# A change to a kernel

A Trainium2 kernel in Tile for eight cores. Each change is traced through the code before it is run; then its result is given, and at the end why.

## The inputs

From the reference program:

~~~python
D_MODEL = 1024
BATCH = 1
SEQ = 256
DEPTH = 1
EPS = 1e-6
PLE_DIM = 256
ATTN_HEADS = 16
HEAD_DIM = 64
ATTN_WIDTH = ATTN_HEADS * HEAD_DIM
MOBA_BLOCK = 256
MOBA_TOPK = 3
Q_CHUNK = 32
SSM_INNER = 2 * D_MODEL
SSM_HEADDIM = 64
SSM_HEADS = SSM_INNER // SSM_HEADDIM
SSM_GROUPS = 4
SSM_STATE = 128
SSM_CONV = 4
SSM_CHUNK = 128
CONV_DIM = SSM_INNER + 2 * SSM_GROUPS * SSM_STATE
DT_MIN = 0.001
DT_MAX = 0.1
D_FF = -(-8 * D_MODEL // (3 * 256)) * 256
IN_SPLITS = (ATTN_WIDTH, ATTN_WIDTH, ATTN_WIDTH, SSM_INNER, CONV_DIM, SSM_HEADS, D_MODEL, D_MODEL)
IN_DIM = sum(IN_SPLITS)
IN_OFFSETS = tuple(np.cumsum(IN_SPLITS)[:-1].tolist())
kernel_name = "hybrid_moba_mamba2_gated_block"
_drawn_inputs = setup_float32
def setup_float32(seed: int = 0) -> dict:
    key = jax.random.key(0)
    ks = jax.random.split(key, 24)
    f32 = jnp.float32
    def normal(k, shape, scale):
        return jax.random.normal(k, shape, f32) * scale
    def gain(k, shape):
        return 1.0 + 0.02 * jax.random.normal(k, shape, f32)
    dt0 = jnp.exp(jax.random.uniform(ks[9], (DEPTH, SSM_HEADS), f32, math.log(DT_MIN), math.log(DT_MAX)))
    return {
        "x": normal(ks[0], (BATCH, SEQ, D_MODEL), 1.0),
        "p": normal(ks[1], (DEPTH, BATCH, SEQ, PLE_DIM), 1.0),
        "ln1_g": gain(ks[2], (DEPTH, D_MODEL)),
        "w_in": normal(ks[3], (DEPTH, D_MODEL, IN_DIM), D_MODEL ** -0.5),
        "q_norm_g": gain(ks[4], (DEPTH, HEAD_DIM)),
        "k_norm_g": gain(ks[5], (DEPTH, HEAD_DIM)),
        "w_o_attn": normal(ks[6], (DEPTH, ATTN_WIDTH, D_MODEL), ATTN_WIDTH ** -0.5),
        "conv_w": normal(ks[7], (DEPTH, SSM_CONV, CONV_DIM), SSM_CONV ** -0.5),
        "conv_b": normal(ks[8], (DEPTH, CONV_DIM), 0.02),
        "dt_bias": dt0 + jnp.log(-jnp.expm1(-dt0)),
        "a_log": jnp.log(jax.random.uniform(ks[10], (DEPTH, SSM_HEADS), f32, 1.0, 16.0)),
        "d_skip": gain(ks[11], (DEPTH, SSM_HEADS)),
        "ssm_norm_g": gain(ks[12], (DEPTH, SSM_INNER)),
        "w_o_ssm": normal(ks[13], (DEPTH, SSM_INNER, D_MODEL), SSM_INNER ** -0.5),
        "w_out": normal(ks[14], (DEPTH, D_MODEL, D_MODEL), D_MODEL ** -0.5),
        "ln2_g": gain(ks[15], (DEPTH, D_MODEL)),
        "w_gate_up": normal(ks[16], (DEPTH, D_MODEL, 2 * D_FF), D_MODEL ** -0.5),
        "w_down": normal(ks[17], (DEPTH, D_FF, D_MODEL), D_FF ** -0.5),
        "ln3_g": gain(ks[18], (DEPTH, D_MODEL)),
        "w_ple_gate": normal(ks[19], (DEPTH, D_MODEL, D_MODEL), D_MODEL ** -0.5),
        "w_ple_proj": normal(ks[20], (DEPTH, PLE_DIM, D_MODEL), PLE_DIM ** -0.5),
    }
def setup_float32(seed=0):
    import zlib
    import numpy as np
    out = dict(_drawn_inputs(seed))
    spreads = {}
    factors = {'ln1_g': 3.549,
     'q_norm_g': 8.0,
     'k_norm_g': 8.0,
     'conv_b': 4.29,
     'd_skip': 7.98,
     'ssm_norm_g': 6.063,
     'ln2_g': 4.598,
     'ln3_g': 8.0}
    for name, (base, spread) in spreads.items():
        noise = np.random.default_rng([zlib.crc32(name.encode()), seed]).standard_normal(out[name].shape)
        drawn = base * np.exp(spread * noise) if base else spread * noise
        out[name] = __import__('jax').numpy.asarray(drawn.astype(out[name].dtype))
    for name, factor in factors.items():
        out[name] = (out[name] * factor).astype(out[name].dtype)
    return out
def setup_inputs():
    return {k: jnp.asarray(v).astype(jnp.bfloat16) for k, v in setup_float32(0).items()}
~~~

## The kernel

This version passes the check below.

~~~python
import contextlib
import concourse.bass as bass
from concourse import mybir
BF = mybir.dt.bfloat16
FH = mybir.dt.float16
F32 = mybir.dt.float32
AF = mybir.ActivationFunctionType
OP = mybir.AluOpType
AX = mybir.AxisListType
NEG = -1.0e30
EPS = 1e-6
SH = ("core_a", "core_b", "hbm")
def input_shard_spec():
    return {
        "w_o_attn": (None, SH, None),
        "w_o_ssm": (None, SH, None),
        "w_down": (None, SH, None),
        "dt_bias": (None, SH),
        "a_log": (None, SH),
        "d_skip": (None, SH),
        "ssm_norm_g": (None, SH),
    }
def kernel(tc, ins, outs):
    nc = tc.nc
    G = [list(range(8))]
    out = outs[0][0]
    x = ins["x"][0]
    V, S, P, T = nc.vector, nc.scalar, nc.gpsimd, nc.tensor
    D = nc.sync
    pid = D.partition_id()
    with (
        tc.sbuf_pool(name="sb", bufs=1) as pool,
        tc.tile_pool(name="ps", bufs=8, space=bass.MemoryType.PSUM) as pp,
        contextlib.ExitStack() as stk,
    ):
        def sb(shape, dt, name):
            return pool.tile(shape, dt, name=name)
        nps = [0]
        def psum(shape, dt=F32):
            nps[0] += 1
            return pp.tile(shape, dt, name=f"p{nps[0]}", tag="b")
        def bc(ap, axis, n):
            a = ap.unsqueeze(axis)
            shp = list(a.shape)
            shp[axis] = n
            return a.to_broadcast(shp)
        def table(name):
            return S.preload_act_table_set(name)
        def after(later, earlier, kind=mybir.DependencyClass.NoSync):
            li = getattr(later, "ins", later)
            ei = getattr(earlier, "ins", earlier)
            tc.add_manual_dep(li, ei.name, mybir.DependencyInfo(kind, mybir.DependencyReason.DATA), reason="order")
        table("natural_log_exp_and_others")
        xt = sb([128, 2, 1024], BF, "xt")
        xv = x.rearrange("(c p) d -> p c d", p=128)
        for c in range(2):
            S.dma_start(out=xt[:, c, :], in_=xv[:, c, :])
        stg = sb([8, 128], BF, "stg")
        S.dma_start(out=stg[:], in_=ins["ln1_g"][0].rearrange("(a c) -> a c", c=128))
        wi = ins["w_in"][0].rearrange("(k p) n -> p k n", p=128)
        def loadw(name, off, n):
            t = sb([128, 8, n], BF, name)
            D.dma_start(out=t[:], in_=wi[:, :, bass.ds(off, n)])
            return t
        wdt = loadw("wdt", pid * 4 + 8192, 4)
        wx = loadw("wx", pid * 256 + 5120, 256)
        grp = pid // 2
        cst = sb([4, 4, 128], BF, "cst")
        cw = ins["conv_w"][0]
        D.dma_start(out=cst[:, 0:2, :].rearrange("k i c -> k (i c)"), in_=cw[:, bass.ds(pid * 256, 256)])
        D.dma_start(out=cst[:, 2:4, :], in_=cw[:, 2048:3072].rearrange("k (b c) -> k b c", b=2)[:, :, bass.ds(grp * 128, 128)])
        cbr = sb([1, 4, 128], BF, "cbr")
        cb = ins["conv_b"]
        D.dma_start(out=cbr[:, 0:2, :].rearrange("o a b -> o (a b)"), in_=cb[:, bass.ds(pid * 256, 256)])
        D.dma_start(out=cbr[:, 2:4, :], in_=cb[:, 2048:3072].rearrange("k (b c) -> k b c", b=2)[:, :, bass.ds(grp * 128, 128)])
        wq = loadw("wq", pid * 128, 128)
        wk = loadw("wk", pid * 128 + 1024, 128)
        wB = loadw("wB", grp * 128 + 7168, 128)
        wC = loadw("wC", grp * 128 + 7680, 128)
        wz = loadw("wz", pid * 256 + 3072, 256)
        wv = loadw("wv", pid * 128 + 2048, 128)
        wos = sb([128, 2, 1024], BF, "wos")
        D.dma_start(out=wos[:], in_=ins["w_o_ssm"][0].rearrange("(a p) n -> p a n", p=128))
        wg = loadw("wg", pid * 256 + 8224, 256)
        xrow = sb([32, 1024], BF, "xrow")
        D.dma_start(out=xrow[:], in_=x[bass.ds(pid * 32, 32), :])
        prow = sb([32, 256], BF, "prow")
        D.dma_start(out=prow[:], in_=ins["p"][0, 0][bass.ds(pid * 32, 32), :])
        woa = sb([128, 1024], BF, "woa")
        D.dma_start(out=woa[:], in_=ins["w_o_attn"][0])
        wout = sb([128, 8, 1024], BF, "wout")
        wov = ins["w_out"][0].rearrange("(k p) n -> p k n", p=128)
        for q in range(4):
            D.dma_start(out=wout[:, 2 * q:2 * q + 2, :], in_=wov[:, 2 * q:2 * q + 2, :])
        wgu = sb([128, 8, 2, 352], BF, "wgu")
        guv = ins["w_gate_up"][0].rearrange("(k p) (u n) -> p k u n", p=128, u=2)
        for q, u in ((0, 0), (1, 0), (0, 1)):
            D.dma_start(out=wgu[:, 4 * q:4 * q + 4, u, :], in_=guv[:, 4 * q:4 * q + 4, u, bass.ds(pid * 352, 352)])
        idf = sb([128, 128], F32, "idf")
        P.memset(idf[:], 1.0)
        P.affine_select(out=idf[:], in_=idf[:], compare_op=OP.is_equal, fill=0.0, base=0, pattern=[[-1, 128]], channel_multiplier=1)
        row = sb([1, 16], BF, "row")
        P.dma_start(out=row[:, 0:4], in_=ins["a_log"][:])
        P.dma_start(out=row[:, 4:8], in_=ins["dt_bias"][:])
        stq = sb([2, 128], BF, "stq")
        P.dma_start(out=stq[0:1, :].rearrange("o (j d) -> o j d", j=2), in_=bc(ins["q_norm_g"][:], 1, 2))
        P.dma_start(out=stq[1:2, :].rearrange("o (j d) -> o j d", j=2), in_=bc(ins["k_norm_g"][:], 1, 2))
        trih = sb([128, 128], FH, "trih")
        P.memset(trih[:], 1.0)
        P.affine_select(out=trih[:], in_=trih[:], compare_op=OP.is_ge, fill=0.0, base=0, pattern=[[1, 128]], channel_multiplier=-1)
        truh = sb([128, 128], FH, "truh")
        P.memset(truh[:], 1.0)
        P.affine_select(out=truh[:], in_=truh[:], compare_op=OP.is_gt, fill=0.0, base=0, pattern=[[-1, 128]], channel_multiplier=1)
        msQ = sb([128, 128], BF, "msQ")
        P.memset(msQ[:], 0.0)
        P.affine_select(out=msQ[:], in_=msQ[:], compare_op=OP.is_ge, fill=NEG, base=0, pattern=[[-1, 128]], channel_multiplier=1)
        sel = sb([4, 256], BF, "sel")
        P.memset(sel[:], 1.0)
        P.affine_select(out=sel[:], in_=sel[:], compare_op=OP.is_ge, fill=0.0, base=0, pattern=[[1, 256]], channel_multiplier=-64)
        P.affine_select(out=sel[:], in_=sel[:], compare_op=OP.is_ge, fill=0.0, base=63, pattern=[[-1, 256]], channel_multiplier=64)
        dcol = sb([4, 1], BF, "dcol")
        P.dma_start(out=dcol[:], in_=ins["d_skip"][0].unsqueeze(1))
        stg2 = sb([18, 128], BF, "stg2")
        P.dma_start(out=stg2[16:18, :], in_=ins["ssm_norm_g"][0].rearrange("(a c) -> a c", c=128))
        P.dma_start(out=stg2[0:8, :], in_=ins["ln2_g"][0].rearrange("(a c) -> a c", c=128))
        P.dma_start(out=stg2[8:16, :], in_=ins["ln3_g"][0].rearrange("(a c) -> a c", c=128))
        mhalf = sb([128, 1], F32, "mhalf")
        P.memset(mhalf[:], -0.5)
        ES = mybir.EngineType
        stk.enter_context(tc.manual_schedule(engines={ES.PE, ES.Activation, ES.DVE}))
        ones = sb([128, 512], BF, "ones")
        V.memset(ones[:], 1.0)
        eps = sb([128, 1], F32, "eps")
        V.memset(eps[:], EPS)
        half = sb([1, 256], BF, "half")
        V.memset(half[:], 0.5)
        raw = sb([128, 2, 260], FH, "raw")
        V.memset(raw[:, :, 0:3], 0.0)
        blk = sb([128, 128], BF, "blk")
        V.memset(blk[:], 0.0)
        V.memset(blk[0:64, 0:64], 1.0)
        V.memset(blk[64:128, 64:128], 1.0)
        def warm(n):
            pw = psum([128, 512])
            for _ in range(n):
                T.matmul(pw[:], lhsT=ones[:, 0:128], rhs=ones[:], start=True, stop=True)
        def rsqrt(dst, src, n):
            S.activation(dst, src, AF.Ln, scale=1.0 / n, bias=eps[0:dst.shape[0], :])
            S.activation(dst, dst, AF.Exp, scale=-0.5)
        warm(9)
        junk = sb([128, 2, 1024], BF, "junk")
        ssx = [sb([128, 2], F32, f"ssx{c}") for c in range(2)]
        rsx = [sb([128, 1], F32, f"rsx{c}") for c in range(2)]
        def sumsq(c):
            n = 576 if c == 0 else 384
            S.activation(junk[:, c, 0:n], xt[:, c, 0:n], AF.Square, accum_out=ssx[c][:, 0:1])
            V.scalar_tensor_tensor(junk[:, c, n:1024], xt[:, c, n:1024], 1.0, xt[:, c, n:1024], op0=OP.mult, op1=OP.mult, accum_out=ssx[c][:, 1:2])
        def rstd(c):
            V.tensor_tensor(rsx[c][:], ssx[c][:, 0:1], ssx[c][:, 1:2], op=OP.add)
            rsqrt(rsx[c][:], rsx[c][:], 1024)
        idb = sb([128, 128], BF, "idb")
        idh = sb([128, 128], FH, "idh")
        V.tensor_copy(idb[:], idf[:])
        V.tensor_copy(idh[:], idf[:])
        sumsq(0)
        rstd(0)
        prm = sb([128, 8], F32, "prm")
        sumsq(1)
        hT = sb([128, 8, 256], FH, "hT")
        dgr = [sb([128, 128], FH, f"dgr{c}") for c in range(2)]
        pts = []
        def xpose(c):
            for lo, hi in ((0, 4), (4, 5), (5, 8)):
                pt = psum([128, hi - lo, 128])
                pts.append(pt)
                for a in range(lo, hi):
                    T.matmul(pt[:, a - lo, :], lhsT=xt[:, c, 128 * a:128 * a + 128], rhs=dgr[c][:], start=True, stop=True)
        def hmul(c):
            t = slice(128 * c, 128 * c + 128)
            V.tensor_tensor(hT[:, 0:4, t], pts[3 * c][:], bc(prm[:, 0:4], 2, 128), op=OP.mult)
            V.tensor_scalar(hT[:, 4, t], pts[3 * c + 1][:, 0, :], prm[:, 4:5], None, op0=OP.mult)
            for a in range(5, 8):
                S.activation(hT[:, a, t], pts[3 * c + 2][:, a - 5, :], AF.Copy, scale=prm[:, a:a + 1])
        V.tensor_scalar(dgr[0][:], idh[:], rsx[0][:], None, op0=OP.mult)
        xpose(0)
        pst = psum([128, 8], BF)
        T.transpose(pst[:], stg[:], idb[0:8, 0:8])
        rstd(1)
        V.tensor_copy(prm[:], pst[:])
        S.activation(dgr[1][:], idh[:], AF.Copy, scale=rsx[1][:])
        hmul(0)
        xpose(1)
        hmul(1)
        warm(1)
        def projT(dst, w, c0, n=128):
            for k in range(8):
                T.matmul(dst, lhsT=w[:, k, c0:c0 + n], rhs=hT[:, k, :], start=(k == 0), stop=(k == 7))
        pcw = psum([128, 26], BF)
        for i in range(4):
            T.transpose(pcw[:, 4 * i:4 * i + 4], cst[:, i, :], idb[0:4, 0:4])
        T.transpose(pcw[:, 16:18], stq[:], idb[0:2, 0:2])
        for i in range(4):
            T.transpose(pcw[:, 18 + 2 * i:19 + 2 * i], cbr[:, i, :], idb[0:1, 0:1])
        pdt = psum([128, 16])
        T.matmul(pdt[:, 8:16], lhsT=ones[0:1, 0:128], rhs=row[:, 0:8], start=True, stop=True)
        for c in range(2):
            for k in range(8):
                T.matmul(pdt[:, 4 * c:4 * c + 4], lhsT=hT[:, k, 128 * c:128 * c + 128], rhs=wdt[:, k, :], start=(k == 0), stop=False)
            T.matmul(pdt[:, 4 * c:4 * c + 4], lhsT=ones[0:1, 0:128], rhs=row[:, 4:8], start=False, stop=True)
        cwh = sb([128, 26], F32, "cwh")
        V.tensor_scalar(cwh[:, 0:16], pcw[:, 0:16], 0.5, None, op0=OP.mult)
        for i in range(18, 26, 2):
            V.tensor_scalar(cwh[:, i:i + 1], pcw[:, i:i + 1], 0.5, None, op0=OP.mult)
        gq = sb([128, 2], F32, "gq")
        V.tensor_scalar(gq[:, 0:1], pcw[:, 16:17], 0.125, None, op0=OP.mult)
        V.tensor_copy(gq[:, 1:2], pcw[:, 17:18])
        dgt = sb([128, 8, 128], FH, "dgt")
        def dtap(i, e):
            if e is V:
                V.tensor_scalar(dgt[:, i, :], idh[:], cwh[:, 8 + i:9 + i], None, op0=OP.mult)
            else:
                S.activation(dgt[:, i, :], idh[:], AF.Copy, scale=cwh[:, 8 + i:9 + i])
        dtap(0, S)
        dtap(1, S)
        dtap(2, V)
        dtr = sb([128, 16], F32, "dtr")
        V.tensor_copy(dtr[:], pdt[:])
        dtn = sb([128, 8], F32, "dtn")
        V.scalar_tensor_tensor(dtn[:], dtr[:, 0:8], -1.0, dtr[:, 0:8], op0=OP.mult, op1=OP.min)
        eA = sb([128, 4], F32, "eA")
        S.activation(eA[:], dtr[:, 8:12], AF.Exp)
        S.activation(dtn[:], dtn[:], AF.Exp)
        S.activation(dtn[:], dtn[:], AF.Ln, bias=1.0)
        for i in range(3, 8):
            dtap(i, V)
        dts = sb([128, 8], F32, "dts")
        V.scalar_tensor_tensor(dts[:], dtr[:, 0:8], 0.0, dtn[:], op0=OP.max, op1=OP.add)
        av = sb([128, 8], F32, "av")
        V.scalar_tensor_tensor(av[:].rearrange("p (c h) -> p c h", c=2), dts[:].rearrange("p (c h) -> p c h", c=2), -1.0, bc(eA[:], 1, 2), op0=OP.mult, op1=OP.mult)
        V.tensor_scalar(av[:], av[:], -60000.0, None, op0=OP.max)
        ah = sb([128, 8], FH, "ah")
        V.tensor_copy(ah[:], av[:])
        dA = sb([128, 8, 128], FH, "dA")
        for i in range(3, 8):
            P.tensor_scalar(dA[:, i, :], truh[:], av[:, i:i + 1], None, op0=OP.mult)
        def dA_act(i):
            S.activation(dA[:, i, :], truh[:], AF.Copy, scale=av[:, i:i + 1])
        u = [sb([128, 2, 256], F32, f"u{i}") for i in range(2)]
        pcv = []
        def tap0(i):
            S.activation(u[i // 2][:, i % 2, :], pcv[i][:], AF.Identity, scale=cwh[:, 4 * i + 3:4 * i + 4], bias=cwh[:, 18 + 2 * i:19 + 2 * i])
        def taps(i):
            for k in (2, 1, 0):
                d = 3 - k
                o = u[i // 2][:, i % 2, d:256]
                V.scalar_tensor_tensor(o, pcv[i][:, 0:256 - d], cwh[:, 4 * i + k:4 * i + k + 1], o, op0=OP.mult, op1=OP.add)
        for c0 in (0, 128):
            pcv.append(psum([128, 256]))
            projT(pcv[-1][:], wx, c0)
        tap0(0)
        dA_act(0)
        dA_act(1)
        tap0(1)
        dA_act(2)
        pqk = psum([128, 2, 256])
        projT(pqk[:, 0, :], wq, 0)
        projT(pqk[:, 1, :], wk, 0)
        sqk = sb([128, 2, 256], BF, "sqk")
        S.activation(sqk[:], pqk[:], AF.Square)
        pcv.append(psum([128, 256]))
        projT(pcv[2][:], wB, 0)
        pms = psum([128, 2, 256])
        T.matmul(pms[:], lhsT=blk[:], rhs=sqk[:], start=True, stop=True)
        rqk = sb([128, 2, 256], F32, "rqk")
        rsqrt(rqk[:], pms[:], 64)
        table("exp_and_others")
        pcv.append(psum([128, 256]))
        projT(pcv[3][:], wC, 0)
        taps(0)
        taps(1)
        for i in range(2):
            V.tensor_copy(raw[:, i, 3:259], pcv[2 + i][:])
        qk = sb([128, 2, 256], FH, "qk")
        for i in range(2):
            V.scalar_tensor_tensor(qk[:, i, :], pqk[:, i, :], gq[:, i:i + 1], rqk[:, i, :], op0=OP.mult, op1=OP.mult)
        dec = sb([128, 2, 4, 128], BF, "dec")
        pR = []
        def decay(c):
            pR.append(psum([128, 4, 128]))
            for h in range(4):
                T.matmul(pR[c][:, h, :], lhsT=dA[:, 4 * c + h, :], rhs=trih[:], start=True, stop=True)
            S.activation(dec[:, c, :, :], pR[c][:], AF.Exp)
        xc = sb([128, 4, 256], BF, "xc")
        ths = [sb([128, 2, 256], F32, f"th{i}") for i in range(2)]
        def tanh(src, sc, i):
            S.activation(ths[i][:], src, AF.Tanh, scale=sc)
        def glu(src, dst, i):
            V.scalar_tensor_tensor(dst, ths[i][:], 1.0, src, op0=OP.add, op1=OP.mult)
        tanh(u[0][:], 1.0, 0)
        pu = psum([128, 2, 256])
        for i in range(2):
            T.matmul(pu[:, i, :], lhsT=cbr[0:1, 2 + i, :], rhs=half[:], start=(i == 0), stop=False, skip_group_check=True)
            for k in range(4):
                T.matmul(pu[:, i, :], lhsT=dgt[:, 4 * i + k, :], rhs=raw[:, i, k:k + 256], start=False, stop=(k == 3), skip_group_check=True)
        pac = psum([128, 4])
        T.matmul(pac[:], lhsT=truh[:], rhs=ah[:, 0:4], start=True, stop=True)
        pE = psum([128, 276])
        for h in range(4):
            o = 64 * (h % 2)
            T.matmul(pE[o:o + 64, 128 * (h // 2):128 * (h // 2) + 128], lhsT=ah[:, 4 + h:5 + h].to_broadcast([128, 64]), rhs=trih[:], start=True, stop=True)
        for j in range(2):
            T.matmul(pE[:, 256 + j:257 + j], lhsT=sel[:, 128 * j:128 * j + 128], rhs=dcol[:], start=True, stop=True)
        T.matmul(pE[:, 258:276], lhsT=stg2[:], rhs=idb[0:18, 0:18], start=True, stop=True)
        tanh(pu[:], 1.0, 1)
        decay(0)
        pE = psum([128, 280])
        T.matmul(pE[:, 276:280], lhsT=truh[:], rhs=ah[:, 0:4], start=True, stop=True)
        for h in range(4):
            o = 64 * (h % 2)
            T.matmul(pE[o:o + 64, 128 * (h // 2):128 * (h // 2) + 128], lhsT=ah[:, 4 + h:5 + h].to_broadcast([128, 64]), rhs=trih[:], start=True, stop=True)
        for j in range(2):
            T.matmul(pE[:, 256 + j:257 + j], lhsT=sel[:, 128 * j:128 * j + 128], rhs=dcol[:], start=True, stop=True)
        T.matmul(pE[:, 258:276], lhsT=stg2[:], rhs=idb[0:18, 0:18], start=True, stop=True)
        decay(1)
        small = sb([128, 20], F32, "small")
        V.tensor_copy(small[:], pE[:, 256:276])
        dsk, prm2 = small[:, 0:2], small[:, 2:20]
        dtw = sb([128, 4], F32, "dtw")
        S.activation(dtw[:], pE[:, 276:280], AF.Exp)
        glu(u[0][:], xc[:, 0:2, :], 0)
        glu(pu[:], xc[:, 2:4, :], 1)
        V.tensor_tensor(dtw[:], dtw[:], dts[:, 0:4], op=OP.mult)
        dgd = sb([128, 2, 128], BF, "dgd")
        for j in range(2):
            P.tensor_scalar(dgd[:, j, :], idf[:], dsk[:, j:j + 1], None, op0=OP.mult)
        wosg = sb([128, 2, 1024], BF, "wosg")
        pS = [None, None]
        pm = [sb([128, 2, 256], FH, f"pm{h}") for h in range(2)]
        smx = [sb([128, 2], F32, f"smx{h}") for h in range(2)]
        ssm = [sb([128, 2], F32, f"ssm{h}") for h in range(2)]
        dgs = sb([128, 2, 2, 128], FH, "dgs")
        PT = sb([128, 2, 3, 128], FH, "PT")
        att = sb([128, 256], BF, "att")
        def scores(h):
            o = 64 * h
            pS[h] = psum([128, 384])
            for c in range(2):
                n, b0 = 128 * (c + 1), 128 * c
                T.matmul(pS[h][:, b0:b0 + n], lhsT=qk[o:o + 64, 0, 128 * c:128 * c + 128], rhs=qk[o:o + 64, 1, 0:n], start=True, stop=False, skip_group_check=True)
                T.matmul(pS[h][:, b0 + 128 * c:b0 + n], lhsT=idb[:], rhs=msQ[:], start=False, stop=True, skip_group_check=True)
        def softmax(h):
            for c in range(2):
                n, b0 = 128 * (c + 1), 128 * c
                V.tensor_reduce(smx[h][:, c:c + 1], pS[h][:, b0:b0 + n], axis=AX.X, op=OP.max, negate=True)
                S.activation(pm[h][:, c, 0:n], pS[h][:, b0:b0 + n], AF.Exp, bias=smx[h][:, c:c + 1], accum_out=ssm[h][:, c:c + 1])
        def diags(h):
            V.reciprocal(ssm[h][:], ssm[h][:])
            for c in range(2):
                V.tensor_scalar(dgs[:, h, c, :], idh[:], ssm[h][:, c:c + 1], None, op0=OP.mult)
        def probs(h):
            p = psum([128, 3, 128])
            for n, (c, kc) in enumerate(((0, 0), (1, 0), (1, 1))):
                T.matmul(p[:, n, :], lhsT=pm[h][:, c, 128 * kc:128 * kc + 128], rhs=dgs[:, h, c, :], start=True, stop=True)
            S.copy(PT[:, h, :, :], p[:])
        for h in range(2):
            scores(h)
        pxt = psum([128, 2, 256], BF)
        for c in range(2):
            for i in range(2):
                T.transpose(pxt[:, c, 128 * i:128 * i + 128], xc[:, i, 128 * c:128 * c + 128], idb[:])
        pcb = psum([128, 3, 128])
        BT, CT = xc[:, 2, :], xc[:, 3, :]
        for n, (s0, l0) in enumerate(((0, 0), (1, 1), (0, 1))):
            T.matmul(pcb[:, n, :], lhsT=BT[:, 128 * s0:128 * s0 + 128], rhs=CT[:, 128 * l0:128 * l0 + 128], start=True, stop=True)
        pz = psum([128, 2, 256])
        projT(pz[:, 0, :], wz, 0)
        projT(pz[:, 1, :], wz, 128)
        cbs = sb([128, 3, 128], BF, "cbs")
        V.tensor_tensor(cbs[:, 0:2, :], pcb[:, 0:2, :], bc(trih[:], 1, 2), op=OP.mult)
        S.copy(cbs[:, 2, :], pcb[:, 2, :])
        gm = sb([128, 2, 4, 128], BF, "gm")
        for e, c, h0, h1 in ((V, 0, 0, 4), (P, 1, 2, 4), (V, 1, 0, 2)):
            e.tensor_tensor(gm[:, c, h0:h1, :], dec[:, c, h0:h1, :], bc(cbs[:, c, :], 1, h1 - h0), op=OP.mult)
        xdt = sb([128, 2, 4, 64], BF, "xdt")
        V.tensor_tensor(xdt[:].rearrange("p c h d -> p (c h) d"), pxt[:].rearrange("p c (h d) -> p (c h) d", d=64), bc(dts[:], 2, 64), op=OP.mult)
        xdw = sb([128, 4, 64], BF, "xdw")
        V.tensor_tensor(xdw[:], pxt[:, 0, :].rearrange("p (h d) -> p h d", d=64), bc(dtw[:], 2, 64), op=OP.mult)
        softmax(0)
        E1 = sb([128, 2, 128], F32, "E1")
        S.activation(E1[:].rearrange("p a b -> p (a b)"), pE[:, 0:256], AF.Exp)
        tanh(pz[:], 0.5, 0)
        table("natural_log_exp_and_others")
        sz = u[0]
        softmax(1)
        glu(pz[:], sz[:], 0)
        P.tensor_scalar(wosg[:, 1, 512:1024], wos[:, 1, 512:1024], prm2[:, 17:18], None, op0=OP.mult)
        pyo = psum([128, 2, 128])
        pyd = psum([128, 2, 256])
        for j in range(2):
            T.matmul(pyd[:, j, :], lhsT=dgd[:, j, :], rhs=xc[:, j, :], start=(j == 0), stop=False, skip_group_check=True)
        for c in range(2):
            for h in range(4):
                o = 64 * (h % 2)
                T.matmul(pyd[o:o + 64, h // 2, 128 * c:128 * c + 128], lhsT=xdt[:, c, h, :], rhs=gm[:, c, h, :], start=False, stop=True, skip_group_check=True)
        for j in range(2):
            T.matmul(pyo[:, j, :], lhsT=xdw[:, 2 * j:2 * j + 2, :], rhs=cbs[:, 2, :], start=True, stop=True)
        pvv = psum([128, 2, 128])
        for c in range(2):
            for k in range(8):
                T.matmul(pvv[:, c, :], lhsT=hT[:, k, 128 * c:128 * c + 128], rhs=wv[:, k, :], start=(k == 0), stop=(k == 7))
        S.activation(wosg[:, 1, 0:512], wos[:, 1, 0:512], AF.Copy, scale=prm2[:, 17:18])
        yz = sb([128, 2, 256], BF, "yz")
        V.scalar_tensor_tensor(yz[:, :, 0:128], pyd[:, :, 0:128], 0.5, sz[:, :, 0:128], op0=OP.mult, op1=OP.mult)
        y1 = sb([128, 2, 128], F32, "y1")
        V.tensor_tensor(y1[:], pyo[:], E1[:], op=OP.mult)
        V.tensor_tensor(y1[:], y1[:], pyd[:, :, 128:256], op=OP.add)
        V.scalar_tensor_tensor(yz[:, :, 128:256], y1[:], 0.5, sz[:, :, 128:256], op0=OP.mult, op1=OP.mult)
        V.tensor_scalar(wosg[:, 0, :], wos[:, 0, :], prm2[:, 16:17], None, op0=OP.mult)
        vt = sb([128, 2, 128], BF, "vt")
        S.copy(vt[:], pvv[:])
        sg = sb([128, 8, 2, 32], FH, "sg")
        rg = sb([128, 8, 2, 32], FH, "rg")
        gc = sb([128, 2, 256], F32, "gc")
        def exchange(dst, src, **kw):
            with tc.collective(replica_groups=G, shared_outs=[dst], sems=1) as cc:
                inc = cc.remote_dma_broadcast_einops(dst, src, remote_sem=cc.sems[0], **kw)
                trig = cc.last_trigger
                cc.wait_inc(cc.sems[0], inc, acquire=[dst])
            return trig
        sqy = sb([128, 2, 256], BF, "sqy")
        P.tensor_tensor(sqy[:], yz[:], yz[:], op=OP.mult)
        def rowproj(dst, mm, vs, after_b=None):
            for b in range(4):
                po = [psum([128, 2, 256])] if b < 3 else [psum([128, 1, 256]) for _ in range(2)]
                for q in range(2):
                    mm(po[q] if b == 3 else po[0], 0 if b == 3 else q, 2 * b + q)
                for i, t in enumerate(po):
                    w = 2 // len(po)
                    a = 2 * b + i * w
                    (V.tensor_copy if (b, i) in vs else S.copy)(dst[:, :, a:a + w, :].rearrange("p s a t -> p a s t"), t[:].rearrange("p a (s t) -> p a s t", t=32))
                if b == 2 and after_b:
                    after_b()
        sB = sb([128, 8, 9, 32], BF, "sB")
        rB = sb([128, 8, 9, 32], BF, "rB")
        sa = sb([128, 8, 8, 32], BF, "sa")
        ra = sb([128, 8, 8, 32], BF, "ra")
        def mm_b(po, q, a):
            for j in range(2):
                T.matmul(po[:, q, :], lhsT=wosg[:, j, 128 * a:128 * a + 128], rhs=yz[:, j, :], start=(j == 0), stop=(j == 1))
        def mm_a(po, q, a):
            T.matmul(po[:, q, :], lhsT=woa[:, 128 * a:128 * a + 128], rhs=att[:], start=True, stop=True)
        def put_ss():
            pss = psum([128, 256])
            for j in range(2):
                T.matmul(pss[:], lhsT=ones[:, 0:128], rhs=sqy[:, j, :], start=(j == 0), stop=(j == 1))
            V.tensor_copy(sB[:, :, 8, :], pss[:].rearrange("p (s t) -> p s t", t=32))
        flat = "p r a t -> p r (a t)"
        with tc.collective(replica_groups=G, shared_outs=[rB[:], ra[:], rg[:]], sems=3) as cc:
            rowproj(sB, mm_b, ((0, 0), (3, 0)), put_ss)
            incB = cc.remote_dma_broadcast_einops(rB[:].rearrange(flat), sB[:].rearrange(flat), remote_sem=cc.sems[0], rearrange="R p S f -> S p R f")
            for h in range(2):
                diags(h)
                probs(h)
            pg = [psum([128, 256]) for _ in range(2)]
            projT(pg[0][:], wg, 0)
            pat = psum([128, 256])
            for h in range(2):
                o = 64 * h
                T.matmul(pat[o:o + 64, :], lhsT=vt[:, 0, o:o + 64], rhs=PT[:, h, 0:2, :], start=True, stop=False, skip_group_check=True)
                T.matmul(pat[o:o + 64, 128:256], lhsT=vt[:, 1, o:o + 64], rhs=PT[:, h, 2, :], start=False, stop=True, skip_group_check=True)
            S.copy(att[:], pat[:])
            projT(pg[1][:], wg, 128)
            for i in range(2):
                V.tensor_scalar(gc[:, i, :], pg[i][:], -80.0, None, op0=OP.max)
            rowproj(sa, mm_a, ((0, 0), (3, 0), (3, 1)))
            inca = cc.remote_dma_broadcast_einops(ra[:].rearrange(flat), sa[:].rearrange(flat), remote_sem=cc.sems[1], rearrange="R p S f -> S p R f")
            S.activation(gc[:], gc[:], AF.Exp, scale=-1.0)
            S.activation(gc[:], gc[:], AF.Ln, bias=1.0)
            cc.wait_inc(cc.sems[0], incB, acquire=[rB[:]])
            rsg = sb([128, 4, 32], F32, "rsg")
            rbp = rB[:, :, 8, :].rearrange("p (g e) t -> p g e t", e=2)
            V.tensor_tensor(rsg[:], rbp[:, :, 0, :], rbp[:, :, 1, :], op=OP.add)
            S.activation(rsg[:], rsg[:], AF.Ln, scale=1.0 / 512, bias=eps[:])
            rsb = sb([128, 4, 32], BF, "rsb")
            S.activation(rsb[:], rsg[:], AF.Exp, scale=-0.5)
            S.activation(sg[:].rearrange("p s i t -> p i s t"), gc[:].rearrange("p i (s t) -> p i s t", t=32), AF.Exp, scale=-1.0)
            incg = cc.remote_dma_broadcast_einops(rg[:].rearrange(flat), sg[:].rearrange(flat), remote_sem=cc.sems[2], rearrange="R p S f -> S p R f")
            trB = cc.last_trigger
            cc.wait_inc(cc.sems[1], inca, acquire=[ra[:]])
            cc.wait_inc(cc.sems[2], incg, acquire=[rg[:]])
        pxr = psum([128, 8, 32], BF)
        for a in range(8):
            T.transpose(pxr[:, a, :], xrow[:, 128 * a:128 * a + 128], idb[0:32, 0:32])
        x0 = sb([128, 8, 32], F32, "x0")
        V.tensor_copy(x0[:], pxr[:])
        ppr = psum([128, 2, 32], BF)
        for a in range(2):
            T.transpose(ppr[:, a, :], prow[:, 128 * a:128 * a + 128], idb[0:32, 0:32])
        pT = sb([128, 2, 32], BF, "pT")
        V.tensor_copy(pT[:], ppr[:])
        def late(t, dst, src, tr):
            i = D.dma_start(out=dst, in_=src)
            after(i, tr, mybir.DependencyClass.Sync)
        wpg = sb([128, 8, 1024], BF, "wpg")
        wpv = ins["w_ple_gate"][0].rearrange("(k p) n -> p k n", p=128)
        late(wgu, wgu[:, 4:8, 1, :], guv[:, 4:8, 1, bass.ds(pid * 352, 352)], trB)
        wd = sb([128, 3, 1024], BF, "wd")
        dv = ins["w_down"][0]
        late(wd, wd[:, 0:2, :], dv[0:256, :].rearrange("(a p) n -> p a n", p=128), trB)
        late(wd, wd[0:96, 2, :], dv[256:352, :], trB)
        warm(10)
        rn = sb([128, 8, 8, 32], BF, "rn")
        pyb = psum([128, 256])
        for r in range(0, 8, 2):
            V.tensor_tensor(rn[:, r:r + 2, :, :], rB[:, r:r + 2, 0:8, :], rsb[:, r // 2, :].unsqueeze(1).unsqueeze(1).to_broadcast([128, 2, 8, 32]), op=OP.mult)
            for q in range(2):
                T.matmul(pyb[:], lhsT=idb[:], rhs=rn[:, r + q, :, :], start=(r + q == 0), stop=(r + q == 7))
        pya = psum([128, 256])
        for r in range(8):
            T.matmul(pya[:], lhsT=idb[:], rhs=ra[:, r, :, :], start=(r == 0), stop=(r == 7))
        m2 = sb([128, 8, 32], F32, "m2")
        V.tensor_tensor(m2[:].rearrange("p (r i) t -> p r (i t)", i=2), pyb[:].rearrange("p (r f) -> p r f", f=64), rg[:, 4:8, :, :].rearrange("p r i t -> p r (i t)"), op=OP.mult)
        m1 = sb([128, 8, 32], F32, "m1")
        mT = sb([128, 8, 32], BF, "mT")
        for q in range(2):
            h4 = slice(4 * q, 4 * q + 4)
            V.tensor_tensor(m1[:, h4, :].rearrange("p (r i) t -> p r (i t)", i=2), pya[:].rearrange("p (r f) -> p r f", f=64)[:, 2 * q:2 * q + 2, :], rg[:, 2 * q:2 * q + 2, :, :].rearrange("p r i t -> p r (i t)"), op=OP.mult)
            V.tensor_tensor(mT[:, h4, :], m1[:, h4, :], m2[:, h4, :], op=OP.add)
        px1 = psum([128, 8, 32])
        for k in range(8):
            for a in range(8):
                T.matmul(px1[:, a, :], lhsT=wout[:, k, 128 * a:128 * a + 128], rhs=mT[:, k, :], start=(k == 0 and a == 0), stop=(k == 7), skip_group_check=True)
        x1b = sb([128, 8, 32], BF, "x1b")
        V.tensor_tensor(x1b[:], px1[:], x0[:], op=OP.add)
        x1 = sb([128, 8, 32], F32, "x1")
        V.tensor_tensor(x1[:], px1[:], x0[:], op=OP.add)
        xa = sb([128, 8, 8, 32], BF, "xa")
        ra1 = sb([128, 8, 32], F32, "ra1")
        with tc.collective(replica_groups=G, shared_outs=[xa[:], ra1[:]], sems=2) as cc:
            incx = cc.remote_dma_broadcast_einops(xa[:].rearrange(flat), x1b[:].rearrange("p a t -> p (a t)"), remote_sem=cc.sems[0], repeat="R p f -> S p R f")
            sq1 = sb([128, 8, 32], BF, "sq1")
            S.activation(sq1[:], x1[:], AF.Square)
            warm(3)
            ps1 = psum([128, 32])
            for a in range(8):
                T.matmul(ps1[:], lhsT=ones[:, 0:128], rhs=sq1[:, a, :], start=(a == 0), stop=(a == 7))
            r1 = sb([128, 32], F32, "r1")
            rsqrt(r1[:], ps1[:], 1024)
            table("exp_and_others")
            incr = cc.remote_dma_broadcast_einops(ra1[:], r1[:], remote_sem=cc.sems[1], repeat="R p f -> S p R f")
            trH = cc.last_trigger
            cc.wait_inc(cc.sems[0], incx, acquire=[xa[:]])
            cc.wait_inc(cc.sems[1], incr, acquire=[ra1[:]])
        for q in range(4):
            late(wpg, wpg[:, 2 * q:2 * q + 2, :], wpv[:, 2 * q:2 * q + 2, :], trH)
        wpp = sb([128, 2, 1024], BF, "wpp")
        late(wpp, wpp[:], ins["w_ple_proj"][0].rearrange("(k p) n -> p k n", p=128), trH)
        for k in range(8):
            V.tensor_scalar(wgu[:, k, :, :], wgu[:, k, :, :], prm2[:, k:k + 1], None, op0=OP.mult)
        warm(6)
        hid = sb([128, 3, 256], BF, "hid")
        R = ra1[:].rearrange("p r t -> p (r t)")
        def plefold(k):
            V.tensor_scalar(wpg[:, k, :], wpg[:, k, :], prm2[:, 8 + k:9 + k], None, op0=OP.mult)
        for j in range(3):
            n = 128 if j < 2 else 96
            pgu = []
            for u in range(2):
                pgu.append(psum([128, 256]))
                for k in range(8):
                    T.matmul(pgu[u][0:n, :], lhsT=wgu[:, k, u, 128 * j:128 * j + n], rhs=xa[:, :, k, :], start=(k == 0), stop=(k == 7))
            gr = sb([128, 256], F32, f"gr{j}")
            V.tensor_tensor(gr[0:n, :], pgu[0][0:n, :], R[0:n, :], op=OP.mult)
            tg = sb([128, 256], F32, f"tg{j}")
            S.activation(tg[0:n, :], gr[0:n, :], AF.Tanh, scale=0.5)
            V.scalar_tensor_tensor(gr[0:n, :], tg[0:n, :], 1.0, gr[0:n, :], op0=OP.add, op1=OP.mult)
            ur = sb([128, 256], F32, f"ur{j}")
            V.tensor_tensor(ur[0:n, :], pgu[1][0:n, :], R[0:n, :], op=OP.mult)
            V.scalar_tensor_tensor(hid[0:n, j, :], gr[0:n, :], 0.5, ur[0:n, :], op0=OP.mult, op1=OP.mult)
        sD = sb([128, 8, 8, 32], BF, "sD")
        rD = sb([128, 8, 8, 32], BF, "rD")
        pod = [psum([128, 2, 256]) for _ in range(3)] + [psum([128, 1, 256]) for _ in range(2)]
        for js in ((0, 1), (2,)):
            for a in range(8):
                t = pod[a // 2] if a < 6 else pod[a - 3]
                q = a % 2 if a < 6 else 0
                for j in js:
                    n = 128 if j < 2 else 96
                    T.matmul(t[:, q, :], lhsT=wd[0:n, j, 128 * a:128 * a + 128], rhs=hid[0:n, j, :], start=(j == 0 and q == 0), stop=(j == 2), skip_group_check=True)
                if js[0] == 2 and (a % 2 == 1 or a == 6):
                    lo, w = (a - 1, 2) if a < 6 else (a, 1)
                    (V.tensor_copy if a in (1, 6, 7) else S.copy)(sD[:, :, lo:lo + w, :].rearrange("p s a t -> p a s t"), t[:].rearrange("p a (s t) -> p a s t", t=32))
        exchange(rD[:].rearrange(flat), sD[:].rearrange(flat), rearrange="R p S f -> S p R f")
        for k in range(8):
            plefold(k)
        ppj = psum([128, 256])
        for k in range(2):
            for j in range(4):
                T.matmul(ppj[32 * j:32 * j + 32, :], lhsT=pT[:, k, :], rhs=wpp[:, k, 256 * j:256 * j + 256], start=(k == 0), stop=(k == 1), tile_position=(0, 32 * j))
        pj2 = sb([128, 256], F32, "pj2")
        V.tensor_scalar(pj2[:], ppj[:], 0.5, None, op0=OP.mult)
        warm(8)
        pdn = psum([128, 256])
        for r in range(8):
            T.matmul(pdn[:], lhsT=idb[:], rhs=rD[:, r, :, :], start=(r == 0), stop=(r == 7))
        x2b = sb([128, 8, 32], BF, "x2b")
        V.tensor_tensor(x2b[:].rearrange("p a t -> p (a t)"), x1[:].rearrange("p a t -> p (a t)"), pdn[:], op=OP.add)
        sq2 = sb([128, 8, 32], BF, "sq2")
        S.activation(sq2[:], x2b[:], AF.Square)
        pgt = psum([128, 256])
        def gate(ks):
            for k in ks:
                for j in range(4):
                    T.matmul(pgt[32 * j:32 * j + 32, :], lhsT=x2b[:, k, :], rhs=wpg[:, k, 256 * j:256 * j + 256], start=(k == 0), stop=(k == 7), tile_position=(0, 32 * j))
        gate(range(0, 3))
        ps2 = psum([128, 1])
        for k in range(8):
            for j in range(4):
                T.matmul(ps2[32 * j:32 * j + 32, :], lhsT=sq2[:, k, :], rhs=ones[:, 0:1], start=(k == 0), stop=(k == 7), tile_position=(0, 32 * j))
        r2 = sb([128, 1], F32, "r2")
        V.tensor_scalar(r2[:], ps2[:], 4.0 / 1024, 4.0 * EPS, op0=OP.mult, op1=OP.add)
        P.tensor_tensor(r2[:], r2[:], mhalf[:, 0:1], op=OP.pow)
        gate(range(3, 8))
        pxt2 = psum([128, 256])
        for a in range(8):
            j, q = a // 2, a % 2
            T.matmul(pxt2[32 * j:32 * j + 32, 128 * q:128 * q + 128], lhsT=x2b[:, a, :], rhs=idb[:], start=True, stop=True, tile_position=(0, 32 * j))
        tg3 = sb([128, 256], F32, "tg3")
        S.activation(tg3[:], pgt[:], AF.Tanh, scale=r2[:, 0:1])
        V.scalar_tensor_tensor(tg3[:], tg3[:], 1.0, pj2[:], op0=OP.add, op1=OP.mult)
        fo = sb([128, 256], BF, "fo")
        V.tensor_tensor(fo[:], tg3[:], pxt2[:], op=OP.add)
        fa = [xa[:].rearrange(flat), rn[:].rearrange(flat)]
        hp = [slice(64 * i, 64 * i + 64) for i in range(2)]
        with tc.collective(replica_groups=G, shared_outs=[fa[i][hp[i], :, :] for i in range(2)], sems=2) as cc:
            inc = [cc.remote_dma_broadcast_einops(fa[i][hp[i], :, :], fo[hp[i], :], remote_sem=cc.sems[i], repeat="R p f -> S p R f") for i in range(2)]
            for i in range(2):
                cc.wait_inc(cc.sems[i], inc[i], acquire=[fa[i][hp[i], :, :]])
        ov = out.rearrange("(r t) (j c) -> j t r c", t=32, c=256)
        for j in range(4):
            (D if j % 2 == 0 else S).dma_start(out=ov[j], in_=fa[j // 2][32 * j:32 * j + 32, :, :])
~~~

## The check

Each version is built for the chip and then run in the instruction-level simulator with its race detector on. The run must end, and the outputs must be finite and agree with the reference within bounds. A version can fail by a data race, a semaphore race, a deadlock, NaN or inf, wrong values, a read of memory that it has not written, or a refusal by the build. The simulator fills memory that was never written with NaN and refuses most reads of bytes that still belong to an earlier tile. Tile gives a tile its slot at its first write; tiles of one tag take their slots in the order in which the code first writes them, while other ready work may be reordered; a deadlock over slots is found when the kernel is built.

## Change 1, to the kernel above

~~~diff
--- before.py
+++ after.py
@@ -312,28 +312,6 @@
             T.matmul(pE[:, 256 + j:257 + j], lhsT=sel[:, 128 * j:128 * j + 128], rhs=dcol[:], start=True, stop=True)
         T.matmul(pE[:, 258:276], lhsT=stg2[:], rhs=idb[0:18, 0:18], start=True, stop=True)
         tanh(pu[:], 1.0, 1)
-        decay(0)
-        pE = psum([128, 280])
-        T.matmul(pE[:, 276:280], lhsT=truh[:], rhs=ah[:, 0:4], start=True, stop=True)
-        for h in range(4):
-            o = 64 * (h % 2)
-            T.matmul(pE[o:o + 64, 128 * (h // 2):128 * (h // 2) + 128], lhsT=ah[:, 4 + h:5 + h].to_broadcast([128, 64]), rhs=trih[:], start=True, stop=True)
-        for j in range(2):
-            T.matmul(pE[:, 256 + j:257 + j], lhsT=sel[:, 128 * j:128 * j + 128], rhs=dcol[:], start=True, stop=True)
-        T.matmul(pE[:, 258:276], lhsT=stg2[:], rhs=idb[0:18, 0:18], start=True, stop=True)
-        decay(1)
-        small = sb([128, 20], F32, "small")
-        V.tensor_copy(small[:], pE[:, 256:276])
-        dsk, prm2 = small[:, 0:2], small[:, 2:20]
-        dtw = sb([128, 4], F32, "dtw")
-        S.activation(dtw[:], pE[:, 276:280], AF.Exp)
-        glu(u[0][:], xc[:, 0:2, :], 0)
-        glu(pu[:], xc[:, 2:4, :], 1)
-        V.tensor_tensor(dtw[:], dtw[:], dts[:, 0:4], op=OP.mult)
-        dgd = sb([128, 2, 128], BF, "dgd")
-        for j in range(2):
-            P.tensor_scalar(dgd[:, j, :], idf[:], dsk[:, j:j + 1], None, op0=OP.mult)
-        wosg = sb([128, 2, 1024], BF, "wosg")
         pS = [None, None]
         pm = [sb([128, 2, 256], FH, f"pm{h}") for h in range(2)]
         smx = [sb([128, 2], F32, f"smx{h}") for h in range(2)]
@@ -348,10 +326,13 @@
                 n, b0 = 128 * (c + 1), 128 * c
                 T.matmul(pS[h][:, b0:b0 + n], lhsT=qk[o:o + 64, 0, 128 * c:128 * c + 128], rhs=qk[o:o + 64, 1, 0:n], start=True, stop=False, skip_group_check=True)
                 T.matmul(pS[h][:, b0 + 128 * c:b0 + n], lhsT=idb[:], rhs=msQ[:], start=False, stop=True, skip_group_check=True)
-        def softmax(h):
+        def rowmax(h):
             for c in range(2):
                 n, b0 = 128 * (c + 1), 128 * c
                 V.tensor_reduce(smx[h][:, c:c + 1], pS[h][:, b0:b0 + n], axis=AX.X, op=OP.max, negate=True)
+        def rowexp(h):
+            for c in range(2):
+                n, b0 = 128 * (c + 1), 128 * c
                 S.activation(pm[h][:, c, 0:n], pS[h][:, b0:b0 + n], AF.Exp, bias=smx[h][:, c:c + 1], accum_out=ssm[h][:, c:c + 1])
         def diags(h):
             V.reciprocal(ssm[h][:], ssm[h][:])
@@ -364,6 +345,28 @@
             S.copy(PT[:, h, :, :], p[:])
         for h in range(2):
             scores(h)
+        decay(0)
+        pE = psum([128, 280])
+        T.matmul(pE[:, 276:280], lhsT=truh[:], rhs=ah[:, 0:4], start=True, stop=True)
+        for h in range(4):
+            o = 64 * (h % 2)
+            T.matmul(pE[o:o + 64, 128 * (h // 2):128 * (h // 2) + 128], lhsT=ah[:, 4 + h:5 + h].to_broadcast([128, 64]), rhs=trih[:], start=True, stop=True)
+        for j in range(2):
+            T.matmul(pE[:, 256 + j:257 + j], lhsT=sel[:, 128 * j:128 * j + 128], rhs=dcol[:], start=True, stop=True)
+        T.matmul(pE[:, 258:276], lhsT=stg2[:], rhs=idb[0:18, 0:18], start=True, stop=True)
+        decay(1)
+        dtw = sb([128, 4], F32, "dtw")
+        S.activation(dtw[:], pE[:, 276:280], AF.Exp)
+        glu(u[0][:], xc[:, 0:2, :], 0)
+        glu(pu[:], xc[:, 2:4, :], 1)
+        small = sb([128, 20], F32, "small")
+        V.tensor_copy(small[:], pE[:, 256:276])
+        dsk, prm2 = small[:, 0:2], small[:, 2:20]
+        V.tensor_tensor(dtw[:], dtw[:], dts[:, 0:4], op=OP.mult)
+        dgd = sb([128, 2, 128], BF, "dgd")
+        for j in range(2):
+            P.tensor_scalar(dgd[:, j, :], idf[:], dsk[:, j:j + 1], None, op0=OP.mult)
+        wosg = sb([128, 2, 1024], BF, "wosg")
         pxt = psum([128, 2, 256], BF)
         for c in range(2):
             for i in range(2):
@@ -381,17 +384,20 @@
         gm = sb([128, 2, 4, 128], BF, "gm")
         for e, c, h0, h1 in ((V, 0, 0, 4), (P, 1, 2, 4), (V, 1, 0, 2)):
             e.tensor_tensor(gm[:, c, h0:h1, :], dec[:, c, h0:h1, :], bc(cbs[:, c, :], 1, h1 - h0), op=OP.mult)
+        rowmax(0)
         xdt = sb([128, 2, 4, 64], BF, "xdt")
         V.tensor_tensor(xdt[:].rearrange("p c h d -> p (c h) d"), pxt[:].rearrange("p c (h d) -> p (c h) d", d=64), bc(dts[:], 2, 64), op=OP.mult)
         xdw = sb([128, 4, 64], BF, "xdw")
         V.tensor_tensor(xdw[:], pxt[:, 0, :].rearrange("p (h d) -> p h d", d=64), bc(dtw[:], 2, 64), op=OP.mult)
-        softmax(0)
         E1 = sb([128, 2, 128], F32, "E1")
         S.activation(E1[:].rearrange("p a b -> p (a b)"), pE[:, 0:256], AF.Exp)
+        rowexp(0)
         tanh(pz[:], 0.5, 0)
+        rowmax(1)
+        rowexp(1)
         table("natural_log_exp_and_others")
+        diags(0)
         sz = u[0]
-        softmax(1)
         glu(pz[:], sz[:], 0)
         P.tensor_scalar(wosg[:, 1, 512:1024], wos[:, 1, 512:1024], prm2[:, 17:18], None, op0=OP.mult)
         pyo = psum([128, 2, 128])
@@ -408,14 +414,18 @@
         for c in range(2):
             for k in range(8):
                 T.matmul(pvv[:, c, :], lhsT=hT[:, k, 128 * c:128 * c + 128], rhs=wv[:, k, :], start=(k == 0), stop=(k == 7))
+        probs(0)
+        pg = [psum([128, 256])]
+        projT(pg[0][:], wg, 0)
         S.activation(wosg[:, 1, 0:512], wos[:, 1, 0:512], AF.Copy, scale=prm2[:, 17:18])
+        V.tensor_scalar(wosg[:, 0, :], wos[:, 0, :], prm2[:, 16:17], None, op0=OP.mult)
         yz = sb([128, 2, 256], BF, "yz")
         V.scalar_tensor_tensor(yz[:, :, 0:128], pyd[:, :, 0:128], 0.5, sz[:, :, 0:128], op0=OP.mult, op1=OP.mult)
         y1 = sb([128, 2, 128], F32, "y1")
         V.tensor_tensor(y1[:], pyo[:], E1[:], op=OP.mult)
         V.tensor_tensor(y1[:], y1[:], pyd[:, :, 128:256], op=OP.add)
         V.scalar_tensor_tensor(yz[:, :, 128:256], y1[:], 0.5, sz[:, :, 128:256], op0=OP.mult, op1=OP.mult)
-        V.tensor_scalar(wosg[:, 0, :], wos[:, 0, :], prm2[:, 16:17], None, op0=OP.mult)
+        diags(1)
         vt = sb([128, 2, 128], BF, "vt")
         S.copy(vt[:], pvv[:])
         sg = sb([128, 8, 2, 32], FH, "sg")
@@ -450,6 +460,7 @@
         def mm_a(po, q, a):
             T.matmul(po[:, q, :], lhsT=woa[:, 128 * a:128 * a + 128], rhs=att[:], start=True, stop=True)
         def put_ss():
+            probs(1)
             pss = psum([128, 256])
             for j in range(2):
                 T.matmul(pss[:], lhsT=ones[:, 0:128], rhs=sqy[:, j, :], start=(j == 0), stop=(j == 1))
@@ -458,17 +469,13 @@
         with tc.collective(replica_groups=G, shared_outs=[rB[:], ra[:], rg[:]], sems=3) as cc:
             rowproj(sB, mm_b, ((0, 0), (3, 0)), put_ss)
             incB = cc.remote_dma_broadcast_einops(rB[:].rearrange(flat), sB[:].rearrange(flat), remote_sem=cc.sems[0], rearrange="R p S f -> S p R f")
-            for h in range(2):
-                diags(h)
-                probs(h)
-            pg = [psum([128, 256]) for _ in range(2)]
-            projT(pg[0][:], wg, 0)
             pat = psum([128, 256])
             for h in range(2):
                 o = 64 * h
                 T.matmul(pat[o:o + 64, :], lhsT=vt[:, 0, o:o + 64], rhs=PT[:, h, 0:2, :], start=True, stop=False, skip_group_check=True)
                 T.matmul(pat[o:o + 64, 128:256], lhsT=vt[:, 1, o:o + 64], rhs=PT[:, h, 2, :], start=False, stop=True, skip_group_check=True)
             S.copy(att[:], pat[:])
+            pg.append(psum([128, 256]))
             projT(pg[1][:], wg, 128)
             for i in range(2):
                 V.tensor_scalar(gc[:, i, :], pg[i][:], -80.0, None, op0=OP.max)
~~~

### Trace

1. The diff, hunk by hunk.
 - Hunk 1 removes `decay(0)`, the second `pE`, `decay(1)`, `small`, `dtw`, both `glu` calls, `dgd` and `wosg` from after `tanh(pu[:], 1.0, 1)`.
 - Hunk 2 splits `softmax` into `rowmax` (VectorE) and `rowexp` (ScalarE).
 - Hunk 3 puts the removed block after `scores(0)` and `scores(1)`, with `small` now after the two `glu` calls.
 - Hunk 4 places `rowmax(0)` before `xdt`, `rowexp(0)` after `E1`, `rowmax(1)`, `rowexp(1)` before the table load, and `diags(0)` after it.
 - Hunk 5 adds `probs(0)` and `pg[0]` after `pvv`, moves `wosg[:, 0, :]` ahead of `yz`, and adds `diags(1)`.
 - Hunk 6 puts `probs(1)` at the head of `put_ss`.
 - Hunk 7 drops the old diags/probs loop and first gate projection, and appends `pg[1]` after `pat`. All PSUM tiles carry tag "b", 8 slots.

2. Names. Does the moved block meet every name before its read? `scores` reads `qk`, `idb`, `msQ`, all made earlier. `decay` and `pR` are defined above `tanh`. `dsk` and `prm2` are bound in the moved block, before `dgd` and before `prm2[:, 17:18]`. `wosg` is created there too, before its first write. `dec` is written by both `decay` calls ahead of `gm`, and `dtw` ahead of `xdw`. `pg` is bound before `pg.append`. `gc` is allocated after `pg[0]`, but it is first written only in the collective. Every name is bound in time.

3. Softmax data. `rowmax(0)` writes `smx[0][:, 0:2]` from `pS[0][:, 0:128]` and `pS[0][:, 128:384]`. `rowexp(0)` then writes `pm[0][:, 0, 0:128]`, `pm[0][:, 1, 0:256]` and both columns of `ssm[0]`. `diags(0)` inverts `ssm[0]` in place, and its call comes after `rowexp(0)`; `diags(1)` likewise follows `rowexp(1)`. `probs` reads (c, kc) = (0,0), (1,0), (1,1), so the unwritten `pm[h][:, 0, 128:256]` is never read. Tile orders the cross-engine pairs from these tracked accesses, and each read has its producer earlier in the text.

4. Activation tables. `rowexp(0)`, `tanh(pz[:], 0.5, 0)` and `rowexp(1)` now run before `table("natural_log_exp_and_others")`, under `exp_and_others`. The Trainium skill, on ScalarE activation LUTs, says that set holds both exp and tanh and that copy is filler in every set. Later Exp and Ln uses stand under the natural-log set, which has both. No function loses its table.

5. Buffer reuse. `sz = u[0]` is overwritten by `glu(pz[:], sz[:], 0)`; does the moved `glu(u[0][:], xc[:, 0:2, :], 0)` still come first? It does, on the same engine. `tanh(pz, 0.5, 0)` rewrites `ths[0]` after that same glu reads it, and the tracked WAR covers ScalarE against VectorE. `dtw` is written by ScalarE, scaled by VectorE and read by `xdw`, in that order.

6. Accumulation bits. In `pS[h]`, c=0 opens at columns 0:128 with `start=True` and ends with the mask matmul; c=1 opens afterwards at 128:384. By the Trainium skill's PSUM page, the second start clears the bits of the whole bank, but the c=0 sum is finished and its data stays. In `pE`, columns 276:280 are finished before the next start. `pg[0]` and the probs tile of `probs(0)` each hold their own slot, so a start in one cannot touch the other.

7. Slots up to `pz`. PE, Activation and DVE are under `manual_schedule`, taken as program order. Before the scores, tiles `pcv0..3`, `pqk`, `pms`, `pu` make seven, `pac` the eighth, and the first `pE` a ninth. Their releases come from `taps`, `raw`, `qk` and `rsqrt`, none of which needs later PE work. `scores(0)` reads `qk`, so VectorE has already passed those reads. From there `pu`, `pS0`, `pS1`, `pR0`, `pE`, `pR1` are six live; `pac` and the dead first `pE` need only PE itself. `pxt` is seventh and reads `xc`, which forces both glu calls, so `pu` is freed. `pcb` then makes at most seven, and `pz` eight even if neither `pR` is read yet. No wait closes on itself here.

8. Slots from `pyd` to `pg[0]`. First writes go `pyd`, `pyo`, `pvv`, probs tile, `pg[0]`. At `pyd`, live at most: `pS0`, `pS1`, `pE`, `pxt`, `pcb`, `pz`, plus `pyd` itself, as both `dec` writes precede `gm`; that is seven. `pyo` is at most the eighth. `pvv` needs a release: `pcb` and `pxt` go through `cbs`, `xdt`, `xdw`, all before `rowmax(1)` on VectorE. The next two need more: `pE` goes with `E1`, `pS0` with `rowexp(0)`, `pS1` with `rowexp(1)`, `pz` with `glu(pz)`. Could one of these stand behind PE work not yet issued? ScalarE's run is `E1`, `rowexp(0)`, `tanh(pz)`, `rowexp(1)`; its newest PE input is `pz`, already issued. VectorE's run through `diags(0)` and `glu(pz)` needs only those. So no cycle forms.

9. Order of `S.copy(PT[:, 0, ...])` on ScalarE. It waits for the `probs(0)` matmuls, which wait for `diags(0)` on VectorE, which waits for `rowexp(0)` on ScalarE; all are earlier than the copy. VectorE's later `yz` and `y1` read `pyd` and `pyo`, issued on PE before the probs matmuls. The chain runs forward.

10. The row projection. `mm_b` reads `yz` and `wosg`, so `pyd` and `pyo` are consumed once it runs. `pg[0]` now stays live across it until the `gc` max. First trip: `po0` beside `pg[0]`, possibly `pvv` and the probs tile, four. Trip b=2: at most `pg[0]`, `pvv`, probs 0, `po0..po2`, six. `put_ss` runs after the b=2 copies are issued and adds probs 1 and `pss`, eight. The two b=3 tiles need two slots; `po0` is copied by VectorE and ScalarE, and `pvv` by `S.copy(vt[:], pvv[:])` ahead of all row copies. `probs(1)` needs `diags(1)`, which VectorE issues before its row copies. Last, `pat` and `pg[1]` come in with `pg[0]` still live, and the `gc` loop frees both gate tiles before the `sa` projection. Holding one bank longer does not exhaust eight.

11. GPSIMD. It gets no new instruction; `dgd` waits for `small`, now later on VectorE, and `gm[:, 1, 2:4]` for `dec` and `cbs`. None touches PSUM: `dsk` and `prm2` are SBUF slices of `small`. VectorE's needs from it run forward: `pyd` on PE wants `dgd` and `gm`, produced without any PE tile after `pcb`.

12. Collectives. The three broadcasts, `incB`, `inca`, `incg`, and their waits are unchanged; `sB` is completely written by `rowproj` and `put_ss` before the first send. SBUF allocations keep their shapes; there is no growth.

13. Weighing. Arithmetic and operands match; only order and bank lifetimes change. The riskiest new access is `pg[0]` held through `rowproj` together with `probs(0)` and `probs(1)`; it is closed by the row copies standing before `put_ss` and by `S.copy(vt[:], pvv[:])` freeing its bank first. The forecast is that the version passes; what is left open is builder scheduling of GPSIMD, which the printed lines do not show.

Verdict before the run: it passes the check (chance of passing: 90 in 100).

### Result

The version passed the check.

## Why change 1 passed

A near version read memory that it had not written, or went out of bounds:

~~~text
concourse.bass_interp.WorkerFailure: Worker process crashed during simulation: 1 (exit code 1), 2 (exit code 1), 3 (exit code 1), 4 (exit code 1), 5 (exit code 1), 6 (exit code 1), 7 (exit code 1), 8 (exit code 1)
Worker 1 raised RuntimeError: Attempt to read data for sbuf tensor smx1_445 (id: 72) accessed memory that's uninitialized
(The other workers' errors are in this exception's `raised`, and on stderr.)
~~~

From that version to this one:

~~~diff
--- before.py
+++ after.py
@@ -394,7 +394,7 @@
         rowexp(0)
         tanh(pz[:], 0.5, 0)
+        rowmax(1)
         rowexp(1)
         table("natural_log_exp_and_others")
-        rowmax(1)
         diags(0)
         sz = u[0]
~~~

The split of `softmax` is where the near version broke. `rowexp(h)` on ScalarE takes `bias=smx[h][:, c:c + 1]`, and the only writer of those two columns is the `V.tensor_reduce` in `rowmax(h)`. The old `softmax` emitted the pair together for each `c`, which protected it in the kernel before. After the split, only the order of the calls does so.

Here `rowmax(1)` stands directly before `rowexp(1)`, so both columns of `smx[1]` have a writer earlier in the text and Tile makes the ScalarE read wait for VectorE. `rowmax(0)` likewise precedes `rowexp(0)`.

The near version had `rowexp(1)`, then the table load, then `rowmax(1)`. Tile tracks dependencies as accesses are traced, so the read had no earlier write to wait for and the later reduction could only be ordered after it. The message names "sbuf tensor smx1_445" as "uninitialized"; the instruction is not named, but the `bias` operand of `rowexp(1)` is the only read of `smx[1]`.

The deciding rule, from the code and the message: a read is ordered only behind a write that comes before it in the program text.

The bank lifetimes also hold: the `gc` loop reads both gate tiles before `rowproj(sa, ...)`.

On a chip. No chip run of this version is shown, and a pass in the simulator leaves that open.

The trace in hindsight. The forecast was right. Step 3 decided it, with "each read has its producer earlier in the text", though it spelled out the `smx` columns only for h=0 and left `rowmax(1)` to the listing in step 1.

Step 8 gives the wrong reason in "as both `dec` writes precede `gm`": the first `pyd` matmul reads `dgd` and `xc`, not `gm`. Also false there is "all before `rowmax(1)` on VectorE": `cbs[:, 2, :]` is an `S.copy`. Step 7 is false in "which forces both glu calls": `pxt` reads only `xc[:, 0:2, :]`, which the first glu writes; it is `pcb`, reading `xc[:, 2, :]` and `xc[:, 3, :]`, that needs the second glu and so has `pu` freed, and the counts there still hold. Step 10 is false in "`po0` is copied by VectorE and ScalarE": `((0, 0), (3, 0))` gives `po0` to VectorE alone. Its "four" also leaves out `pS1`, which `rowexp(1)` may not yet have read when `po0` is first written; five still fit in eight slots. The result settles the slot doubt and the GPSIMD scheduling left open in step 13.

To carry over. When a fused helper is split into a producer call and a consumer call on different engines, check for every index that the producer call stands before the consumer in the text, because Tile cannot order a read behind a write that comes later.
